# Expert accumulation for the non-TensorE picks moved from VectorE to a ScalarE multiply and a GpSimd add inside the gather loop

A Trainium2 kernel in raw Bass, reviewed for correctness before it was run.

## The reference

~~~python
import jax, jax.numpy as jnp
from jax import lax
import numpy as np
D_MODEL = 1024
BATCH = 1
SEQ = 512
DEPTH = 2
N_MIXERS = 2
N_A_LAYERS = (DEPTH + 1) // 2
N_B_LAYERS = DEPTH // 2
RMS_EPS = 1e-6
GLA_HEADS = 4
GLA_DK = D_MODEL // 2 // GLA_HEADS
GLA_DV = D_MODEL // GLA_HEADS
GLA_GATE_RANK = 16
GLA_TAU = 16.0
GLA_CHUNK = 64
GLA_IN = 2 * GLA_HEADS * GLA_DK + 2 * GLA_HEADS * GLA_DV + GLA_GATE_RANK
SWA_HEAD_DIM = 64
SWA_Q_HEADS = D_MODEL // SWA_HEAD_DIM
SWA_KV_HEADS = 2
SWA_GROUP = SWA_Q_HEADS // SWA_KV_HEADS
SWA_WINDOW = 128
SWA_BLOCK = 128
ROPE_THETA = 500000.0
ROPE_DIM = SWA_HEAD_DIM // 4
SWA_IN = (SWA_Q_HEADS + 2 * SWA_KV_HEADS) * SWA_HEAD_DIM
PEER_HEADS = 8
PEER_N_KEYS = 128
PEER_N_EXPERTS = PEER_N_KEYS * PEER_N_KEYS
PEER_QDIM = 128
PEER_HALF = PEER_QDIM // 2
PEER_TOPK = 16
PEER_TOKEN_BLOCK = 128
kernel_name = "hybrid_gla_swa_peer_trunk"
def rms_norm(t, gain):
    t32 = t.astype(jnp.float32)
    y = t32 * lax.rsqrt(jnp.mean(t32 * t32, axis=-1, keepdims=True) + RMS_EPS)
    return (y * gain.astype(jnp.float32)).astype(t.dtype)
def gla_mixer(h, w_in, w_alpha, b_alpha, norm_gain, w_out):
    B, S, _ = h.shape
    H, dk, dv, C = GLA_HEADS, GLA_DK, GLA_DV, GLA_CHUNK
    proj = h @ w_in
    q, k, v, r, lr = jnp.split(proj, [H * dk, 2 * H * dk, 2 * H * dk + H * dv, 2 * H * dk + 2 * H * dv], axis=-1)
    log_a = jax.nn.log_sigmoid((lr @ w_alpha + b_alpha).astype(jnp.float32)) / GLA_TAU
    nc = S // C
    def to_chunks(t, d):
        return t.astype(jnp.float32).reshape(B, nc, C, H, d).transpose(1, 0, 3, 2, 4)
    qc = to_chunks(q, dk) * (dk ** -0.5)
    kc = to_chunks(k, dk)
    vc = to_chunks(v, dv)
    gc = to_chunks(log_a, dk)
    causal = jnp.tril(jnp.ones((C, C), dtype=bool))
    def step(state, xs):
        qb, kb, vb, gb = xs
        b = jnp.cumsum(gb, axis=-2)
        b_last = b[..., -1:, :]
        q_dec = qb * jnp.exp(b)
        k_inv = kb * jnp.exp(-b)
        attn = jnp.where(causal, jnp.einsum('bhid,bhjd->bhij', q_dec, k_inv), 0.0)
        o = jnp.einsum('bhij,bhjv->bhiv', attn, vb) + jnp.einsum('bhid,bhdv->bhiv', q_dec, state)
        k_fwd = kb * jnp.exp(b_last - b)
        state = jnp.exp(b_last[..., 0, :])[..., None] * state + jnp.einsum('bhjd,bhjv->bhdv', k_fwd, vb)
        return state, o
    s0 = jnp.zeros((B, H, dk, dv), jnp.float32)
    _, o = lax.scan(step, s0, (qc, kc, vc, gc))
    o = o.transpose(1, 0, 3, 2, 4).reshape(B, S, H, dv)
    o = rms_norm(o, norm_gain).reshape(B, S, H * dv)
    o = o * jax.nn.silu(r.astype(jnp.float32))
    return o.astype(h.dtype) @ w_out
def apply_partial_rotary(t, cos, sin):
    half = ROPE_DIM // 2
    t32 = t.astype(jnp.float32)
    x1, x2, rest = t32[..., :half], t32[..., half:ROPE_DIM], t32[..., ROPE_DIM:]
    rot = jnp.concatenate([x1 * cos - x2 * sin, x2 * cos + x1 * sin, rest], axis=-1)
    return rot.astype(t.dtype)
def swa_mixer(h, positions, w_in, b_in, q_gain, k_gain, sinks, w_out, b_out):
    B, S, _ = h.shape
    Hq, Hkv, G, hd, BLK = SWA_Q_HEADS, SWA_KV_HEADS, SWA_GROUP, SWA_HEAD_DIM, SWA_BLOCK
    proj = h @ w_in + b_in
    q, k, v = jnp.split(proj, [Hq * hd, (Hq + Hkv) * hd], axis=-1)
    q = rms_norm(q.reshape(B, S, Hq, hd), q_gain)
    k = rms_norm(k.reshape(B, S, Hkv, hd), k_gain)
    v = v.reshape(B, S, Hkv, hd)
    inv_freq = ROPE_THETA ** (-jnp.arange(0, ROPE_DIM, 2, dtype=jnp.float32) / ROPE_DIM)
    ang = positions.astype(jnp.float32)[..., None] * inv_freq
    cos, sin = jnp.cos(ang)[:, :, None, :], jnp.sin(ang)[:, :, None, :]
    q = apply_partial_rotary(q, cos, sin)
    k = apply_partial_rotary(k, cos, sin)
    nb = S // BLK
    qb = q.reshape(B, nb, BLK, Hkv, G, hd)
    def with_prev(t):
        t = t.reshape(B, nb, BLK, Hkv, hd)
        prev = jnp.pad(t[:, :-1], ((0, 0), (1, 0), (0, 0), (0, 0), (0, 0)))
        return jnp.concatenate([prev, t], axis=2)
    kk, vv = with_prev(k), with_prev(v)
    scores = jnp.einsum('bnqhgd,bnkhd->bhgnqk', qb, kk).astype(jnp.float32) * (hd ** -0.5)
    rel = jnp.arange(BLK)[:, None] + BLK - jnp.arange(2 * BLK)[None, :]
    band = (rel >= 0) & (rel < SWA_WINDOW)
    key_pos = jnp.arange(nb)[:, None] * BLK + jnp.arange(2 * BLK)[None, :] - BLK
    mask = band[None] & (key_pos >= 0)[:, None, :]
    scores = jnp.where(mask, scores, -jnp.inf)
    sink = sinks.astype(jnp.float32).reshape(Hkv, G)[None, :, :, None, None]
    m = jnp.maximum(scores.max(axis=-1), sink)
    p = jnp.exp(scores - m[..., None])
    denom = p.sum(axis=-1) + jnp.exp(sink - m)
    p = p / denom[..., None]
    o = jnp.einsum('bhgnqk,bnkhd->bnqhgd', p.astype(vv.dtype), vv).reshape(B, S, Hq * hd)
    return o @ w_out + b_out
def peer_ffn(h, w_q, sub_keys, u, v):
    B, S, D = h.shape
    T = B * S
    K, BLK = PEER_TOPK, PEER_TOKEN_BLOCK
    xt = h.reshape(T // BLK, BLK, D)
    def block(xb):
        q = (xb @ w_q).reshape(BLK, PEER_HEADS, PEER_QDIM)
        s1 = jnp.einsum('thd,hkd->thk', q[..., :PEER_HALF], sub_keys[:, 0]).astype(jnp.float32)
        s2 = jnp.einsum('thd,hkd->thk', q[..., PEER_HALF:], sub_keys[:, 1]).astype(jnp.float32)
        v1, i1 = lax.top_k(s1, K)
        v2, i2 = lax.top_k(s2, K)
        cand = (v1[..., :, None] + v2[..., None, :]).reshape(BLK, PEER_HEADS, K * K)
        sc, ci = lax.top_k(cand, K)
        e = jnp.take_along_axis(i1, ci // K, axis=-1) * PEER_N_KEYS + jnp.take_along_axis(i2, ci % K, axis=-1)
        g = jax.nn.softmax(sc, axis=-1)
        ue = u[e]
        ve = v[e]
        a = jax.nn.gelu(jnp.einsum('thkd,td->thk', ue, xb).astype(jnp.float32), approximate=False) * g
        return jnp.einsum('thk,thkd->td', a.astype(xb.dtype), ve)
    return lax.map(block, xt).reshape(B, S, D)
def setup_inputs(seed: int = 0) -> dict:
    key = jax.random.key(seed)
    ks = jax.random.split(key, 20)
    f32 = jnp.float32
    D = D_MODEL
    def w(k, shape, fan_in):
        return jax.random.normal(k, shape, f32) * (fan_in ** -0.5)
    def gain(k, shape):
        return 1.0 + 0.02 * jax.random.normal(k, shape, f32)
    return {
        "x": jax.random.normal(ks[0], (BATCH, SEQ, D), f32),
        "positions": jnp.broadcast_to(jnp.arange(SEQ, dtype=jnp.int32), (BATCH, SEQ)),
        "ln_mix": gain(ks[1], (DEPTH, D)),
        "ln_ffn": gain(ks[2], (DEPTH, D)),
        "gla_w_in": w(ks[3], (N_A_LAYERS, D, GLA_IN), D),
        "gla_w_alpha": w(ks[4], (N_A_LAYERS, GLA_GATE_RANK, GLA_HEADS * GLA_DK), GLA_GATE_RANK),
        "gla_b_alpha": 0.1 * jax.random.normal(ks[5], (N_A_LAYERS, GLA_HEADS * GLA_DK), f32),
        "gla_norm": gain(ks[6], (N_A_LAYERS, GLA_HEADS, GLA_DV)),
        "gla_w_out": w(ks[7], (N_A_LAYERS, GLA_HEADS * GLA_DV, D), GLA_HEADS * GLA_DV),
        "swa_w_in": w(ks[8], (N_B_LAYERS, D, SWA_IN), D),
        "swa_b_in": 0.02 * jax.random.normal(ks[9], (N_B_LAYERS, SWA_IN), f32),
        "swa_q_norm": gain(ks[10], (N_B_LAYERS, SWA_HEAD_DIM)),
        "swa_k_norm": gain(ks[11], (N_B_LAYERS, SWA_HEAD_DIM)),
        "swa_sinks": 0.5 * jax.random.normal(ks[12], (N_B_LAYERS, SWA_Q_HEADS), f32),
        "swa_w_out": w(ks[13], (N_B_LAYERS, SWA_Q_HEADS * SWA_HEAD_DIM, D), SWA_Q_HEADS * SWA_HEAD_DIM),
        "swa_b_out": 0.02 * jax.random.normal(ks[14], (N_B_LAYERS, D), f32),
        "peer_w_q": w(ks[15], (DEPTH, D, PEER_HEADS * PEER_QDIM), D),
        "peer_keys": w(ks[16], (DEPTH, PEER_HEADS, 2, PEER_N_KEYS, PEER_HALF), PEER_HALF),
        "peer_u": w(ks[17], (DEPTH, PEER_N_EXPERTS, D), D),
        "peer_v": w(ks[18], (DEPTH, PEER_N_EXPERTS, D), D),
    }
def reference(x, positions, ln_mix, ln_ffn, gla_w_in, gla_w_alpha, gla_b_alpha, gla_norm, gla_w_out,
              swa_w_in, swa_b_in, swa_q_norm, swa_k_norm, swa_sinks, swa_w_out, swa_b_out,
              peer_w_q, peer_keys, peer_u, peer_v):
    h = x
    for layer in range(DEPTH):
        j = layer // N_MIXERS
        hn = rms_norm(h, ln_mix[layer])
        if layer % N_MIXERS == 0:
            mix = gla_mixer(hn, gla_w_in[j], gla_w_alpha[j], gla_b_alpha[j], gla_norm[j], gla_w_out[j])
        else:
            mix = swa_mixer(hn, positions, swa_w_in[j], swa_b_in[j], swa_q_norm[j], swa_k_norm[j],
                            swa_sinks[j], swa_w_out[j], swa_b_out[j])
        h = h + mix
        h = h + peer_ffn(rms_norm(h, ln_ffn[layer]), peer_w_q[layer], peer_keys[layer], peer_u[layer], peer_v[layer])
    return h
_drawn_inputs = setup_inputs
def setup_inputs(seed=0):
    import zlib
    import numpy as np
    out = dict(_drawn_inputs(seed))
    spreads = {}
    factors = {'ln_ffn': 8.0,
     'gla_norm': 5.104,
     'swa_b_in': 3.134,
     'swa_q_norm': 8.0,
     'swa_k_norm': 8.0,
     'swa_sinks': 148.375,
     'swa_b_out': 3.37,
     'peer_w_q': 3.1,
     'peer_keys': 3.089,
     'peer_u': 3.403,
     'peer_v': 3.084}
    for name, (base, spread) in spreads.items():
        noise = np.random.default_rng([zlib.crc32(name.encode()), seed]).standard_normal(out[name].shape)
        drawn = base * np.exp(spread * noise) if base else spread * noise
        out[name] = __import__('jax').numpy.asarray(drawn.astype(out[name].dtype))
    for name, factor in factors.items():
        out[name] = (out[name] * factor).astype(out[name].dtype)
    return out
~~~

## The kernel before

This version passed the check below.

Parts that the change does not touch are left out, as marked.

~~~python
from contextlib import ExitStack
from itertools import chain
import numpy as np
import concourse.bass as bass
from concourse import mybir
F32 = mybir.dt.float32
U32 = mybir.dt.uint32
I32 = mybir.dt.int32
ALU = mybir.AluOpType
ACT = mybir.ActivationFunctionType
AX = mybir.AxisListType.X
P = 128
D = 1024
SEQ = 512
BLOCKS = SEQ // P
KT = D // P
EPS = 1e-6
HEADS_A, DK, DV, CHUNK, RANK, TAU = 4, 128, 256, 64, 16, 16.0
HEADS_Q, HEADS_KV, HD, WINDOW = 16, 2, 64, 128
GROUP = HEADS_Q // HEADS_KV
ROPE_HALF = HD // 4 // 2
THETA = 500000.0
HEADS_P, KEYS, HALF, TOPK = 8, 128, 64, 16
EXPERTS = KEYS * KEYS
ROWS = 4
LISTED = ROWS * TOPK + (TOPK - ROWS) * ROWS
PICKS = HEADS_P * TOPK
BATCH = 8
ROUNDS = PICKS // BATCH
SLOTS = 9
STAGES = 2 * BLOCKS
STRIP = 256
STRIPS = (20, 13)
RESIDENT = 9
CUTS = 2
CUT = 8 // CUTS
STREAMED = tuple(s - RESIDENT for s in STRIPS)
PARTS = 4
PART = HEADS_P // PARTS
SAYS = ({11: "r", 15: "y", 16: "pq0", 17: "pq1", 18: "pq2", 19: "pq3"},
        {8: "y", 9: "pq0", 10: "pq1", 11: "pq2", 12: "pq3"})
DONE = [[SAYS[layer].get(n) for n in range(RESIDENT, STRIPS[layer])] for layer in range(2)]
FREED = [[e for event in events for e in [None] * (CUTS - 1) + [event]] for events in DONE]
GAIN_AT = (13 - RESIDENT, 10 - RESIDENT)
AHEAD, AHEAD_AT, REST_AT = 5, 10, 5
KEYS_AT = (16 - RESIDENT, 10 - RESIDENT)
BEAT = 1
BEATS = PICKS // BEAT
VECTOR = {
    "first": (
        ((),) * 2 + ((4,),) + ((),) + ((1, 4, 7),) + ((0, 2, 4, 6),) + ((1, 3, 5, 7),) * 2 +
        ((0, 2, 4, 6),) * 3 + ((1, 4, 7),) + ((2, 6),) + ((),) * 3),
    "gla": (
        ((1, 4, 7),) * 3 + ((0, 2, 4, 6),) + ((1, 4, 7),) * 2 + ((0, 2, 4, 6),) + ((1, 3, 5, 7),) +
        ((0, 3, 6),) + ((2, 6),) + ((1, 4),) + ((2, 6),) + ((4,),) + ((),) * 3),
    "swa": (
        ((1, 4, 7),) * 2 + ((0, 2, 4, 6),) + ((0, 4),) + ((1, 5),) + ((0, 3, 6),) + ((2, 6),) +
        ((1, 4, 7),) * 2 + ((2, 6),) + ((1, 3, 5, 7),) + ((0, 3, 6),) + ((),) * 4),
}
TENSOR = {kind: tuple(tuple(i for i in range(BATCH) if i not in v) for v in of) for kind, of in VECTOR.items()}
FOLD_AT = 14
def kind_of(s):
    return "first" if s == 0 else "gla" if s < BLOCKS - 1 else "swa"
def pick_number(s, r, i):
    return (s * ROUNDS + r) * BATCH + i
TURNED = [pick_number(s, r, i) for s in range(STAGES) for r in range(ROUNDS) for i in TENSOR[kind_of(s)][r]]
TURN_OF = {n: turn for turn, n in enumerate(TURNED)}
AT = {
    "gla": {
        "pe": {"hT": 7, "q0": 12, "q1": 24, "k0": 29, "k1": 38, "v0": 43, "v1": 45, "v2": 49, "v3": 52, "attn": 56,
               "r0": 56, "r1": 56, "r2": 60, "upd": 62, "r3": 62, "o0": 64, "o1": 64, "oT": 69, "out0": 71,
               "out1": 73, "out2": 76, "out3": 79, "h2T": 84, "pq0": 84, "sc0": 86, "pq1": 88, "sc1": 90, "pq2": 94,
               "sc2": 94, "pq3": 105, "sc3": 118},
        "act": {"sq": 6, "var": 8, "hT": 10, "lr": 28, "ln": 45, "decay": 49, "v": 56, "mask": 60, "silu": 66,
                "state1": 68, "osqrt": 68, "oT": 70, "x2": 83, "var2": 84, "h2T": 86, "ev0": 87, "ev1": 92, "ex0": 96,
                "ev2": 96, "ex1": 105, "ev3": 111, "ex2": 116, "ex3": 23},
        "dve": {"var": 8, "h": 9, "absx": 43, "b": 47, "qd": 53, "mask": 57, "state0": 65, "state1": 69, "o": 69,
                "x2": 84, "var2": 85, "h2": 85, "pick00": 91, "pick01": 93, "pick02": 93, "pick03": 93, "pick04": 93,
                "pick05": 93, "pick06": 97, "pick07": 98, "pick10": 98, "pick11": 101, "pick12": 101, "pick13": 101,
                "pick14": 102, "pick15": 107, "pick16": 107, "pick17": 107, "pick20": 112, "pick21": 112,
                "pick22": 112, "pick23": 114, "pick24": 114, "pick25": 115, "pick26": 121, "pick27": 127, "pick30": 1,
                "pick31": 1, "pick32": 13, "pick33": 13, "pick34": 13, "pick35": 16, "pick36": 24, "pick37": 24},
    },
    "swa": {
        "pe": {"hT": 4, "q0": 13, "q1": 16, "q2": 18, "q3": 22, "kv": 25, "qT": 32, "s0": 34, "s1": 38, "pT0": 42,
               "s2": 42, "o0": 49, "pT1": 51, "s3": 51, "o1": 58, "pT2": 61, "o2": 64, "pT3": 67, "o3": 68, "oT": 70,
# ... lines 87 to 98 left out
    },
    "first": {
        "pe": {"hT": 34, "q0": 37, "q1": 39, "k0": 43, "k1": 46, "v0": 54, "v1": 54, "v2": 60, "v3": 60, "attn": 61,
               "r0": 64, "r1": 66, "r2": 69, "upd": 70, "r3": 72, "o0": 74, "o1": 74, "oT": 76, "out0": 78,
# ... lines 103 to 114 left out
LATE_FROM = {"gla": ((3, 0), 3), "swa": ((3, 0), 3)}
LATE = {
# ... lines 117 to 126 left out
HEAD_START = {"pe": ["pq", "scores"], "act": ["pq", "gexp"], "dve": ["gshift", "experts"]}
LOWEST = -3.0e38
HIDDEN = -1e30
SELECT = {
# ... lines 131 to 134 left out
CHOSEN = {
# ... lines 136 to 139 left out
ATTEND = {
# ... lines 141 to 143 left out
EVENTS = {
# ... lines 145 to 159 left out
class Prep:
    def __init__(self, kind, p):
        self.kind, self.p = kind, p
        self.layer = 0 if kind == "gla" else 1
# ... lines 164 to 196 left out
def build(nc, x, positions, gain_mix, gain_ffn, strips0, strips1, w_lr, w_alpha, b_alpha, gla_gain,
# ... lines 198 to 200 left out
    h1 = nc.dram_tensor("h1", [SEQ, D], F32, kind="Internal").ap()
    with ExitStack() as ctx:
        def sb(name, shape, dt=F32):
            return ctx.enter_context(nc.sbuf_tensor(name, shape, dt))
        def sem(name):
            return ctx.enter_context(nc.semaphore(name))
        ring = sb("ring", [P, SLOTS, 2 * D])
        pick = sb("pick", [P, BLOCKS * PICKS], U32)
        gate = sb("gate", [P, BLOCKS * PICKS])
        h_now = sb("h_now", [P, D])
        dots = sb("dots", [P, SLOTS])
        gelu = sb("gelu", [P, SLOTS])
        coef = sb("coef", [P, SLOTS])
        diag = sb("diag", [P, 4, P])
        side = sb("side", [P, D])
        resident = sb("resident", [P, RESIDENT, KT, STRIP])
        stream = sb("stream", [P, KT, STRIP])
        arena = sb("arena", [P, 6144])
        xc = sb("xc", [P, D])
        actT = sb("actT", [P, KT, P])
        past = sb("past", [P, D])
# ... lines 222 to 230 left out
        ggla = sb("ggla", [P, KT])
        lrT = sb("lrT", [RANK, P])
        gqk = sb("gqk", [P, 2, HD])
        sink = sb("sink", [P, HEADS_Q])
        cosb = sb("cosb", [P, BLOCKS * ROPE_HALF])
        sinb = sb("sinb", [P, BLOCKS * ROPE_HALF])
        stat = sb("stat", [P, 6, HEADS_Q + HEADS_KV])
        mx = sb("mx", [P, 3, HEADS_Q])
        acc = ctx.enter_context(nc.psum_tensor("acc", [P, D], F32))
        ps = ctx.enter_context(nc.psum_tensor("ps", [P, 6, 512], F32))
        got = [sem(f"got{s}") for s in range(SLOTS)]
        used = [sem(f"used{s}") for s in range(SLOTS)]
        dotted = sem("dotted")
        gelued = sem("gelued")
        weighed = sem("weighed")
        diag_ready = sem("diag_ready")
        side_begun = sem("side_begun")
        side_folded = sem("side_folded")
        acc_taken = sem("acc_taken")
        stored = sem("stored")
        h_taken = sem("h_taken")
        said = {"pe": sem("pe_said"), "act": sem("act_said"), "dve": sem("dve_said")}
        chosen = {"pe": sem("pe_chosen"), "act": sem("act_chosen"), "dve": sem("dve_chosen")}
        own = {"pe": sem("pe_step"), "act": sem("act_step"), "dve": sem("dve_step"), "pool": sem("pool_step")}
        passed = {e: sem(e + "_passed") for e in own}
        x_loaded = sem("x_loaded")
        gain_loaded = sem("gain_loaded")
        small_loaded = sem("small_loaded")
        bias_loaded = sem("bias_loaded")
        res_loaded = [sem(f"res_loaded{i}") for i in range(RESIDENT)]
        slot_loaded = [sem(f"slot_loaded{c}") for c in range(CUTS)]
        ring_loaded = [sem(f"ring_loaded{i}") for i in range(SLOTS)]
        strip_used = sem("strip_used")
        consts_loaded = sem("consts_loaded")
# ... lines 265 to 269 left out
        N_CONST_LOADS, N_CONST_LATE = 3, 4
        N_CONST_MADE = 14
# ... lines 272 to 352 left out
        def pq0(prep):
            return 16 if prep.layer == 0 else 9
        def released(eng, n):
            eng.wait_ge(used[n % SLOTS], n // SLOTS + 1)
        def began_by(eng, who, event):
            eng.wait_ge(chosen[who], HEAD_START[who].index(event) + 1)
        def late_from(prep):
            return ((PARTS, 0), PARTS) if prep.first and prep.layer == 0 else LATE_FROM[prep.kind]
        def together(tail, prep_parts):
            tail, prep_parts = iter(tail), iter(prep_parts)
            a, b = next(tail, None), next(prep_parts, None)
            while a is not None or b is not None:
                if b is None or (a is not None and a <= b):
                    yield a
                    a = next(tail, None)
# ... lines 368 to 370 left out
        def beside(half, prep_parts):
            per = BATCH // BEAT
            done = 0
            def serve(until):
# ... lines 375 to 383 left out
        block = ctx.enter_context(nc.Block())
        @block.sync
        def _(sp):
            def freed(prep, n):
                event = FREED[prep.layer][n]
                if event is None:
                    sp.wait_ge(strip_used, prep.strips_used(n))
                else:
                    said_by(sp, "pe", prep, event)
            def load_block(prep):
                src = x if prep.layer == 0 else h1
                stage = prep.p + BLOCKS * prep.layer
                if stage == 1:
                    sp.wait_ge(side_begun, 1)
                elif stage:
                    released(sp, pick_number(stage - 1, 0, VECTOR[kind_of(stage - 1)][0][0]))
                if prep.layer == 1:
                    sp.wait_ge(stored, prep.p * 16 + 17)
                sp.dma_start(xc[:], src[prep.p * P:(prep.p + 1) * P, :]).then_inc(x_loaded, 16)
                if prep.layer == 0:
                    if stage:
                        said_by(sp, "pe", before(prep), "scores3")
                    sp.dma_start(walpha, w_alpha).then_inc(small_loaded, 16)
                else:
                    said_by(sp, "pe", before(prep), "scores3")
                    sp.dma_start(bias_q, b_in[:, 0:D]).then_inc(small_loaded, 16)
                    sp.dma_start(bias_kv, b_in[:, D:D + STRIP]).then_inc(small_loaded, 16)
            def load_kept(prep, n):
                sp.dma_start(resident[:, n].rearrange("p k c -> p (k c)"), strips[prep.layer][n])\
                  .then_inc(res_loaded[n], 16)
            def load_kept_ahead(prep):
                said_by(sp, "pe", before(prep), "v")
                for n in range(AHEAD):
                    released(sp, pick_number(BLOCKS - 2, AHEAD_AT + n - 1, 0))
                    load_kept(prep, n)
            def load_kept_rest(prep):
                said_by(sp, "pe", prep, "q")
                for n in range(AHEAD, RESIDENT):
                    released(sp, pick_number(BLOCKS - 1, REST_AT + n - AHEAD - 1, 0))
                    load_kept(prep, n)
            def load_streamed(prep):
                if prep.layer == 1:
                    said_by(sp, "pe", prep, "o3")
                    sp.dma_start(bias_out, b_out).then_inc(bias_loaded, 16)
                opening = prep.first and prep.layer == 0
                if opening:
                    for n in range(SLOTS):
                        sp.dma_start(ring[:, n, :], strips[0][RESIDENT + n]).then_inc(ring_loaded[n], 16)
                for n in range(STREAMED[prep.layer]):
                    if n == GAIN_AT[prep.layer]:
# ... lines 434 to 440 left out
                    for c in range(CUTS):
                        if opening and n < SLOTS:
                            break
                        if n > (SLOTS if opening else 0):
                            freed(prep, (n - 1) * CUTS + c)
                        elif not opening:
# ... lines 447 to 484 left out
            close(STAGES - 1, 1)
            sp.wait_ge(stored, 16 * STAGES + 1)
        @block.gpsimd
        def _(pool):
            step = Steps(pool, own["pool"], passed["pool"])
            made = [0]
            def const(ins):
                made[0] += 1
                ins.then_inc(consts_made, 1)
                pool.wait_ge(consts_made, made[0])
            const(pool.memset(ident[:], 0.0))
            const(pool.affine_select(out=ident[:], in_=ident[:], compare_op=ALU.not_equal, fill=1.0, base=0,
                                     pattern=[[-1, P]], channel_multiplier=1))
            const(pool.memset(causal[:], 1.0))
            const(pool.affine_select(out=causal[:], in_=causal[:], compare_op=ALU.is_ge, fill=0.0, base=0,
                                     pattern=[[1, P]], channel_multiplier=-1))
            const(pool.memset(causal[0:CHUNK, CHUNK:P], 0.0))
            const(pool.memset(band[:, 0:P], HIDDEN))
            const(pool.memset(band[:, P:2 * P], 0.0))
            const(pool.affine_select(out=band[:, P:2 * P], in_=band[:, P:2 * P], compare_op=ALU.is_ge, fill=HIDDEN,
                                     base=0, pattern=[[-1, P]], channel_multiplier=1))
            const(pool.memset(ones[:], 1.0))
            const(pool.memset(scan_keep[:], 1.0))
            const(pool.memset(scan_keep[:].rearrange("p (c t) -> p c t", t=CHUNK)[:, :, 0:1], 0.0))
            const(pool.iota(iota16[:], [[1, TOPK]], base=0, channel_multiplier=0,
                            allow_small_or_imprecise_dtypes=True))
            const(pool.memset(past[:], 0.0))
            for j in range(ROPE_HALF):
                f = float(np.float32(THETA) ** np.float32(-2.0 * j / (2 * ROPE_HALF)))
                last = pool.memset(invf[:, j:j + 1], f)
                if j < ROPE_HALF - 1:
                    step(last)
            const(last)
            assert made[0] == N_CONST_MADE
            def stage(s, prep, layer):
                for part in range(PARTS):
                    begin = part * PICKS // PARTS
                    if prep.first and layer == 0 and part == 0:
                        began_by(pool, "dve", "experts")
                        alone(pool, passed["pool"])
                        gathers(s, layer, begin, begin + TOPK)
                        begin += TOPK
                    said_by(pool, "dve", prep, f"experts{part}")
                    alone(pool, passed["pool"])
                    gathers(s, layer, begin, (part + 1) * PICKS // PARTS)
            def gathers(s, layer, begin, end):
                for i in range(begin, end):
                    n = s * PICKS + i
                    if n >= SLOTS:
                        released(pool, n - SLOTS)
                        alone(pool, passed["pool"])
                    elif SAYS[0].get(RESIDENT + n, "r") not in ("r", "y", "pq0"):
                        said_by(pool, "pe", Prep("gla", 0), SAYS[0][RESIDENT + n])
                        alone(pool, passed["pool"])
                    col = n - layer * BLOCKS * PICKS
                    pool.indirect_dma_start(
                        ring[:, n % SLOTS, :], None, tables[layer],
                        bass.IndirectOffsetOnAxis(ap=pick[:, col:col + 1], axis=0),
                    ).then_inc(got[n % SLOTS], 16)
            for s in range(BLOCKS):
                stage(s, Prep("gla", s), 0)
            for s in range(BLOCKS, STAGES):
                stage(s, Prep("swa", s - BLOCKS), 1)
        @block.vector
        def _(dve):
            step = Steps(dve, own["dve"], passed["dve"])
            def say(prep, event, ins):
                ins.then_inc(said["dve"], 1)
            def variance(prep, n, scale, event):
                v = stat[:, 1, 0:n]
                say(prep, event, dve.tensor_scalar(v, stat[:, 0, 0:n], scale, EPS, ALU.mult, ALU.add))
                said_by(dve, "dve", prep, event)
                return v
            def root(prep, n, v, sqrt_event):
# ... lines 559 to 562 left out
                step(dve.tensor_tensor(u, t, v, ALU.mult))
                step(dve.tensor_scalar(t, u, -0.5, 1.5, ALU.mult, ALU.add))
                step(dve.tensor_tensor(v, r, t, ALU.mult))
                return v
            def normed(prep, at):
# ... lines 568 to 573 left out
                for b, event in enumerate(("h_a", "h")):
                    half = slice(b * 512, (b + 1) * 512)
                    say(prep, event, dve.tensor_scalar(h[:, half], xc[:, half], r, None, ALU.mult))
            def gla(prep, at):
                step.restart()
# ... lines 579 to 648 left out
            def swa(prep, at):
                step.restart()
                yield from normed(prep, at)
                NH = HEADS_Q + HEADS_KV
# ... lines 653 to 767 left out
            def choose(prep, at, part, heads, ahead=False):
                H = len(heads)
# ... lines 770 to 825 left out
                def pairs():
# ... lines 827 to 853 left out
                    step(dve.scalar_tensor_tensor(b, b, float(ROWS * (TOPK - ROWS)), place[:, 1, hs], ALU.subtract,
                                                  ALU.max))
                def experts():
                    yield at[f"pick{part}6"]
                    if ahead:
                        began_by(dve, "act", "gexp")
                    else:
                        said_by(dve, "act", prep, f"gexp{part}")
                    step(dve.tensor_reduce(gsm[:, 0, hs], ef[:, 1, hs], AX, ALU.add))
                    step(dve.reciprocal(gsm[:, 1, hs], gsm[:, 0, hs]))
                    step(dve.tensor_tensor(
# ... lines 865 to 879 left out
                    step.settle()
                    step(dve.tensor_reduce(ef[:, :, hs].rearrange("p a h k -> p a (h k)"), hits, AX, ALU.add))
                    step(dve.scalar_tensor_tensor(ef[:, 0, hs], ef[:, 0, hs], float(KEYS), ef[:, 1, hs], ALU.mult,
                                                  ALU.add))
                    dve.tensor_copy(pick[:, cols], ef[:, 0, hs].rearrange("p h k -> p (h k)"))\
                       .then_inc(chosen["dve"], 1)
                return highest, next_highest, pairs, experts
            def preps(prep):
                return (gla if prep.kind == "gla" else swa)(prep, AT[prep.kind]["dve"])
            def take_h(s):
                dve.wait_ge(dotted, s * PICKS + 1)
                dve.tensor_copy(h_now[:], h_next).then_inc(h_taken, 1)
                dve.wait_ge(h_taken, s + 1)
                if isinstance(s, int) and s == 0:
                    dve.tensor_copy(side[:], xc[:]).then_inc(side_begun, 1)
                    dve.wait_ge(side_begun, 1)
            def serve(s, layer):
                vector = VECTOR[kind_of(s)]
                copied = kind_of(s) == "first"
                def add(r, i):
                    mine = vector[r]
                    n = pick_number(s, r, i)
                    dve.wait_ge(weighed, n + 1)
                    began = True
                    if i != mine[0]:
                        released(dve, pick_number(s, r, mine[mine.index(i) - 1]))
                    elif any(vector[:r]):
                        last = max(m for m in range(r) if vector[m])
                        released(dve, pick_number(s, last, vector[last][-1]))
                    elif not copied:
                        began = False
                        dve.wait_ge(side_folded, s + 1)
                    slot = n % SLOTS
                    dve.scalar_tensor_tensor(side[:], ring[:, slot, D:2 * D], coef[:, slot:slot + 1],
                                             (side if began else xc)[:], ALU.mult, ALU.add).then_inc(used[slot], 1)
                def part(r, picks):
                    for i in picks:
                        n = pick_number(s, r, i)
                        slot = n % SLOTS
                        dve.wait_ge(got[slot], n // SLOTS * 16 + 16)
                        dve.tensor_tensor_reduce(ring[:, slot, 0:D], ring[:, slot, 0:D], h_now[:], 1.0, 0.0, ALU.mult,
                                                 ALU.add, dots[:, slot:slot + 1]).then_inc(dotted, 1)
                        if i > 0 and i - 1 in vector[r]:
                            add(r, i - 1)
                        if i == 0 and r > 0 and BATCH - 1 in vector[r - 1]:
                            add(r - 1, BATCH - 1)
                return part
            def angles():
                dve.wait_ge(consts_late, 16 * N_CONST_LATE)
                step(dve.tensor_copy(posf, posi))
                for b in range(BLOCKS):
                    step.mark(dve.tensor_scalar(angle[:, 0, b, :], invf, posf[:, b:b + 1], None, ALU.mult))
                step.settle()
                TWO_PI = 2.0 * np.pi
                c1 = 6.28125
                c2 = float(np.float32(TWO_PI - c1) - np.float32(TWO_PI - c1) % np.float32(2.0 ** -20))
                c3 = float(TWO_PI - c1 - c2)
                ROUND = 1.5 * 2.0 ** 23
                PI = 3.1415925
                for w, turn in ((1, 0.0), (2, 0.25)):
                    a, k = angle[:, w], angle[:, 3]
                    step(dve.tensor_scalar(k, angle[:, 0], 1.0 / TWO_PI, turn, ALU.mult, ALU.add))
                    step(dve.tensor_scalar(k, k, ROUND, None, ALU.add))
                    step(dve.tensor_scalar(k, k, ROUND, None, ALU.subtract))
                    step(dve.scalar_tensor_tensor(a, k, -c1, angle[:, 0], ALU.mult, ALU.add))
                    step(dve.scalar_tensor_tensor(a, k, -c2, a, ALU.mult, ALU.add))
                    step(dve.scalar_tensor_tensor(a, k, -c3, a, ALU.mult, ALU.add))
                    step(dve.tensor_scalar(a, a, turn * TWO_PI, PI, ALU.add, ALU.min))
                    step.mark(dve.tensor_scalar(a, a, -PI, None, ALU.max))
                    step.settle()
                dve.memset(dots[:], 0.0).then_inc(consts_dve, 1)
            def stage(s, layer, pieces):
                take_h(s)
                beside(serve(s, layer), pieces)
            dve.wait_ge(consts_made, N_CONST_MADE)
            dve.sem_inc(dotted, 1)
            dve.sem_inc(side_folded, 1)
            rest = gla(Prep("gla", 0), opening("dve"))
            for piece in rest:
# ... lines 959 to 962 left out
                if piece in LATE["dve"].values():
                    break
            stage(0, 0, chain([piece], rest, gla(Prep("gla", 1), AT["first"]["dve"])))
            for s in range(1, BLOCKS - 1):
                stage(s, 0, together(tail(Prep("gla", s)), preps(Prep("gla", s + 1))))
            stage(BLOCKS - 1, 0, together(tail(Prep("gla", BLOCKS - 1)), preps(Prep("swa", 0))))
            for s in range(BLOCKS, STAGES - 1):
                stage(s, 1, together(tail(Prep("swa", s - BLOCKS)), preps(Prep("swa", s - (BLOCKS - 1)))))
            stage(STAGES - 1, 1, tail(Prep("swa", BLOCKS - 1)))
        @block.scalar
        def _(act):
# ... lines 974 to 1005 left out
            def gla(prep, at):
# ... lines 1007 to 1050 left out
                yield from select(prep, at)
            def swa(prep, at):
                step.restart()
                yield from normed(prep, at)
# ... lines 1055 to 1097 left out
            def select(prep, at):
# ... lines 1099 to 1111 left out
                if prep.first and prep.layer == 0:
                    yield at["ev0"]
                    began_by(act, "pe", "pq")
                    act.activation(pqT[:, 0, :], ps[:, 2, 0:P], ACT.Copy).then_inc(chosen["act"], 1)
                    said_by(act, "pe", prep, "pq0")
                    say(act.activation(pqT[:, 1, :], ps[:, 3, 0:P], ACT.Copy))
                    yield from turn_out(1)
                    began_by(act, "dve", "gshift")
# ... lines 1120 to 1134 left out
            def weigh(prep, at, j):
                yield at[f"ex{j}"]
                hs = slice(PART * j, PART * (j + 1))
                if prep.first and prep.layer == 0 and j == 0:
                    hs = slice(1, PART)
                said_by(act, "dve", prep, f"gshift{j}")
                act.activation(ef[:, 1, hs], ef[:, 0, hs], ACT.Exp).then_inc(chosen["act"], 1)
            def tail(prep):
                for j in range(late_from(prep)[1], PARTS):
                    yield from weigh(prep, AT[prep.kind]["act"], j)
            def preps(prep):
                return (gla if prep.kind == "gla" else swa)(prep, AT[prep.kind]["act"])
            def serve(s, layer):
                tensor = TENSOR[kind_of(s)]
                def part(r, picks):
                    for i in picks:
                        n = pick_number(s, r, i)
                        slot = n % SLOTS
                        act.wait_ge(dotted, n + 2)
                        act.activation(gelu[:, slot:slot + 1], dots[:, slot:slot + 1], ACT.Gelu).then_inc(gelued, 1)
                        act.wait_ge(gelued, n + 1)
                        col = n - layer * BLOCKS * PICKS
                        act.activation(coef[:, slot:slot + 1], gate[:, col:col + 1], ACT.Copy,
                                       scale=gelu[:, slot:slot + 1]).then_inc(weighed, 1)
                        if i not in tensor[r]:
                            continue
                        act.wait_ge(weighed, n + 1)
                        turn = TURN_OF[n]
                        if turn >= 4:
                            released(act, TURNED[turn - 4])
                        act.activation(diag[:, turn % 4, :], ident[:], ACT.Copy,
                                       scale=coef[:, slot:slot + 1]).then_inc(diag_ready, 1)
                return part
            def close(s, prep):
                if prep:
                    said_by(act, "pe", prep, "scores3")
                released(act, pick_number(s, ROUNDS - 1, BATCH - 1))
                act.wait_ge(stored, s * 16 + 1)
                for b in range(2):
                    act.activation(y_sb[:, b * 512:(b + 1) * 512], acc[:, b * 512:(b + 1) * 512],
                                   ACT.Copy).then_inc(acc_taken, 1)
            def stage(s, layer, prep, pieces):
                beside(serve(s, layer), pieces)
                close(s, prep)
# ... lines 1179 to 1183 left out
            for piece in rest:
# ... lines 1185 to 1189 left out
                if piece in LATE["act"].values():
                    break
            stage(0, 0, Prep("gla", 1), chain([piece], rest, gla(Prep("gla", 1), AT["first"]["act"])))
            for s in range(1, BLOCKS - 1):
                stage(s, 0, Prep("gla", s + 1), together(tail(Prep("gla", s)), preps(Prep("gla", s + 1))))
            stage(BLOCKS - 1, 0, Prep("swa", 0), together(tail(Prep("gla", BLOCKS - 1)), preps(Prep("swa", 0))))
            for s in range(BLOCKS, STAGES - 1):
                stage(s, 1, Prep("swa", s - (BLOCKS - 1)),
                      together(tail(Prep("swa", s - BLOCKS)), preps(Prep("swa", s - (BLOCKS - 1)))))
            stage(STAGES - 1, 1, None, tail(Prep("swa", BLOCKS - 1)))
        @block.tensor
        def _(pe):
# ... lines 1202 to 1223 left out
            def cut_done(n, c, ins):
                if n >= RESIDENT and c < CUTS - 1:
                    used_up(ins)
            def left(prep, n, bank, side):
                w = strip(prep, n)
                for c in range(2):
# ... lines 1230 to 1288 left out
            def gla(prep, at):
# ... lines 1290 to 1352 left out
                yield from select(prep, at)
            def swa(prep, at):
                yield from normed(prep, at)
                for n in range(4):
# ... lines 1357 to 1408 left out
            def spread_gain(prep):
                pe.wait_ge(gain_loaded, (prep.p + prep.layer * BLOCKS) * 16 + 16)
                for b in range(2):
                    i = pe.matmul(ps[:, 2 + b, :], ones[0:1, :], ffn_gain[:, b * 512:(b + 1) * 512], start=True,
                                  stop=True)
                say(i)
            def select(prep, at):
# ... lines 1416 to 1430 left out
                for j in range(PARTS):
                    yield at[f"pq{j}"]
                    ahead = prep.first and prep.layer == 0 and j == 0
                    say(first_head(prep) if ahead else query(prep, j))
                    yield at[f"sc{j}"]
                    if j == 0:
                        pe.wait_ge(keys_loaded, (prep.p + prep.layer * BLOCKS) * 16 + 16)
                    said_by(pe, "act", prep, f"pq{j}")
                    if j == 1 and prep.first and prep.layer == 0:
                        began_by(pe, "dve", "gshift")
                    if j >= 2:
                        said_by(pe, "dve", prep, f"seen{j - 2}")
                    for half in range(2):
                        rows = slice(half * HALF, (half + 1) * HALF)
                        for h in range(1 if ahead else 0, PART):
                            i = pe.matmul(ps[:, (4, 0)[j % 2] + half, h * KEYS:(h + 1) * KEYS],
                                          pqT[rows, PART * j + h, :], keysT[rows, PART * j + h, :], start=True,
                                          stop=True)
                    say(i)
            def preps(prep):
                return (gla if prep.kind == "gla" else swa)(prep, AT[prep.kind]["pe"])
            def serve(s, layer):
                tensor = TENSOR[kind_of(s)]
                def part(r, picks):
                    if r == FOLD_AT and picks[0] == 0:
                        fold(s, VECTOR[kind_of(s)])
                    for i in picks:
                        if i not in tensor[r]:
                            continue
                        n = pick_number(s, r, i)
                        slot, turn = n % SLOTS, TURN_OF[n]
                        pe.wait_ge(diag_ready, turn + 1)
                        for b in range(2):
                            m = pe.matmul(acc[:, b * 512:(b + 1) * 512], diag[:, turn % 4, :],
                                          ring[:, slot, D + b * 512:D + (b + 1) * 512],
                                          start=(r == 0 and i == tensor[0][0]), stop=True, skip_group_check=True)
                        m.then_inc(used[slot], 1)
                return part
            def fold(s, vector):
                last = max(r for r in range(ROUNDS) if vector[r])
                released(pe, pick_number(s, last, vector[last][-1]))
                for b in range(2):
                    m = pe.matmul(acc[:, b * 512:(b + 1) * 512], ident[:], side[:, b * 512:(b + 1) * 512],
                                  start=False, stop=True, skip_group_check=True)
                m.then_inc(side_folded, 1)
            def stage(s, layer, pieces):
                pe.wait_ge(acc_taken, s * 2 + 1)
                beside(serve(s, layer), pieces)
# ... lines 1479 to 1481 left out
            for piece in rest:
                if piece in LATE["pe"].values():
                    break
            stage(0, 0, chain([piece], rest, gla(Prep("gla", 1), AT["first"]["pe"])))
            for s in range(1, BLOCKS - 1):
                stage(s, 0, preps(Prep("gla", s + 1)))
            stage(BLOCKS - 1, 0, preps(Prep("swa", 0)))
            for s in range(BLOCKS, STAGES - 1):
                stage(s, 1, preps(Prep("swa", s - (BLOCKS - 1))))
            stage(STAGES - 1, 1, ())
def in_strips(w):
    n = w.shape[1] // STRIP
    return w.reshape(KT, P, n, STRIP).transpose(2, 1, 0, 3).reshape(n, P, KT * STRIP)
def kernel(x, positions, ln_mix, ln_ffn, gla_w_in, gla_w_alpha, gla_b_alpha, gla_norm, gla_w_out, swa_w_in, swa_b_in,
# ... lines 1496 to 1527 left out
    args = [nc.dram_tensor(k, v.shape, mybir.dt.from_np(v.dtype), kind="ExternalInput").ap()
            for k, v in arrays.items()]
    out = nc.dram_tensor("out_0", [SEQ, D], F32, kind="ExternalOutput").ap()
# ... lines 1531 to 1534 left out
~~~

## The change

The picks that TensorE does not accumulate used to be scaled and added into `side` by VectorE. ScalarE now scales the gathered `v` row in place by `coef`, and GpSimd adds it to `side` just before it gathers again into that ring slot. This relieves VectorE, which keeps the dot products and the preparation of the next block. The table of such picks becomes `ADDED`, thinner and more regular, and a new semaphore `multiplied` hands rows from ScalarE to GpSimd.

~~~diff
--- before.py
+++ after.py
@@ -45,27 +45,22 @@
 AHEAD, AHEAD_AT, REST_AT = 5, 10, 5
 KEYS_AT = (16 - RESIDENT, 10 - RESIDENT)
 BEAT = 1
 BEATS = PICKS // BEAT
-VECTOR = {
-    "first": (
-        ((),) * 2 + ((4,),) + ((),) + ((1, 4, 7),) + ((0, 2, 4, 6),) + ((1, 3, 5, 7),) * 2 +
-        ((0, 2, 4, 6),) * 3 + ((1, 4, 7),) + ((2, 6),) + ((),) * 3),
-    "gla": (
-        ((1, 4, 7),) * 3 + ((0, 2, 4, 6),) + ((1, 4, 7),) * 2 + ((0, 2, 4, 6),) + ((1, 3, 5, 7),) +
-        ((0, 3, 6),) + ((2, 6),) + ((1, 4),) + ((2, 6),) + ((4,),) + ((),) * 3),
-    "swa": (
-        ((1, 4, 7),) * 2 + ((0, 2, 4, 6),) + ((0, 4),) + ((1, 5),) + ((0, 3, 6),) + ((2, 6),) +
-        ((1, 4, 7),) * 2 + ((2, 6),) + ((1, 3, 5, 7),) + ((0, 3, 6),) + ((),) * 4),
+ADDED = {
+    "first": ((),) * 3 + ((2, 6),) + ((1, 4, 7),) * 7 + ((2, 6),) + ((),) * 4,
+    "gla": ((1, 4, 7),) * 11 + ((2, 6),) + ((),) * 4,
+    "swa": ((1, 4, 7),) * 11 + ((),) * 5,
 }
-TENSOR = {kind: tuple(tuple(i for i in range(BATCH) if i not in v) for v in of) for kind, of in VECTOR.items()}
+TENSOR = {kind: tuple(tuple(i for i in range(BATCH) if i not in v) for v in of) for kind, of in ADDED.items()}
 FOLD_AT = 14
 def kind_of(s):
     return "first" if s == 0 else "gla" if s < BLOCKS - 1 else "swa"
 def pick_number(s, r, i):
     return (s * ROUNDS + r) * BATCH + i
 TURNED = [pick_number(s, r, i) for s in range(STAGES) for r in range(ROUNDS) for i in TENSOR[kind_of(s)][r]]
 TURN_OF = {n: turn for turn, n in enumerate(TURNED)}
+ADDED_PICKS = [n for n in range(STAGES * PICKS) if n not in TURN_OF]
 AT = {
     "gla": {
         "pe": {"hT": 7, "q0": 12, "q1": 24, "k0": 29, "k1": 38, "v0": 43, "v1": 45, "v2": 49, "v3": 52, "attn": 56,
                "r0": 56, "r1": 56, "r2": 60, "upd": 62, "r3": 62, "o0": 64, "o1": 64, "oT": 69, "out0": 71,
@@ -242,8 +237,9 @@
         used = [sem(f"used{s}") for s in range(SLOTS)]
         dotted = sem("dotted")
         gelued = sem("gelued")
         weighed = sem("weighed")
+        multiplied = sem("multiplied")
         diag_ready = sem("diag_ready")
         side_begun = sem("side_begun")
         side_folded = sem("side_folded")
         acc_taken = sem("acc_taken")
@@ -395,9 +391,9 @@
                 stage = prep.p + BLOCKS * prep.layer
                 if stage == 1:
                     sp.wait_ge(side_begun, 1)
                 elif stage:
-                    released(sp, pick_number(stage - 1, 0, VECTOR[kind_of(stage - 1)][0][0]))
+                    released(sp, pick_number(stage - 1, 0, ADDED[kind_of(stage - 1)][0][0]))
                 if prep.layer == 1:
                     sp.wait_ge(stored, prep.p * 16 + 17)
                 sp.dma_start(xc[:], src[prep.p * P:(prep.p + 1) * P, :]).then_inc(x_loaded, 16)
                 if prep.layer == 0:
@@ -526,11 +522,32 @@
                         begin += TOPK
                     said_by(pool, "dve", prep, f"experts{part}")
                     alone(pool, passed["pool"])
                     gathers(s, layer, begin, (part + 1) * PICKS // PARTS)
+            def add(n):
+                s, at = divmod(n, PICKS)
+                r, i = divmod(at, BATCH)
+                added = ADDED[kind_of(s)]
+                pool.wait_ge(multiplied, ADDED_PICKS.index(n) + 1)
+                began = True
+                if i != added[r][0]:
+                    released(pool, pick_number(s, r, added[r][added[r].index(i) - 1]))
+                elif any(added[:r]):
+                    last = max(m for m in range(r) if added[m])
+                    released(pool, pick_number(s, last, added[last][-1]))
+                elif kind_of(s) == "first":
+                    pool.wait_ge(side_begun, 1)
+                else:
+                    began = False
+                    pool.wait_ge(side_folded, s + 1)
+                slot = n % SLOTS
+                pool.tensor_tensor(side[:], ring[:, slot, D:2 * D], (side if began else xc)[:],
+                                   ALU.add).then_inc(used[slot], 1)
             def gathers(s, layer, begin, end):
                 for i in range(begin, end):
                     n = s * PICKS + i
+                    if n >= SLOTS and n - SLOTS not in TURN_OF:
+                        add(n - SLOTS)
                     if n >= SLOTS:
                         released(pool, n - SLOTS)
                         alone(pool, passed["pool"])
                     elif SAYS[0].get(RESIDENT + n, "r") not in ("r", "y", "pq0"):
@@ -893,37 +910,15 @@
                 if isinstance(s, int) and s == 0:
                     dve.tensor_copy(side[:], xc[:]).then_inc(side_begun, 1)
                     dve.wait_ge(side_begun, 1)
             def serve(s, layer):
-                vector = VECTOR[kind_of(s)]
-                copied = kind_of(s) == "first"
-                def add(r, i):
-                    mine = vector[r]
-                    n = pick_number(s, r, i)
-                    dve.wait_ge(weighed, n + 1)
-                    began = True
-                    if i != mine[0]:
-                        released(dve, pick_number(s, r, mine[mine.index(i) - 1]))
-                    elif any(vector[:r]):
-                        last = max(m for m in range(r) if vector[m])
-                        released(dve, pick_number(s, last, vector[last][-1]))
-                    elif not copied:
-                        began = False
-                        dve.wait_ge(side_folded, s + 1)
-                    slot = n % SLOTS
-                    dve.scalar_tensor_tensor(side[:], ring[:, slot, D:2 * D], coef[:, slot:slot + 1],
-                                             (side if began else xc)[:], ALU.mult, ALU.add).then_inc(used[slot], 1)
                 def part(r, picks):
                     for i in picks:
                         n = pick_number(s, r, i)
                         slot = n % SLOTS
                         dve.wait_ge(got[slot], n // SLOTS * 16 + 16)
                         dve.tensor_tensor_reduce(ring[:, slot, 0:D], ring[:, slot, 0:D], h_now[:], 1.0, 0.0, ALU.mult,
                                                  ALU.add, dots[:, slot:slot + 1]).then_inc(dotted, 1)
-                        if i > 0 and i - 1 in vector[r]:
-                            add(r, i - 1)
-                        if i == 0 and r > 0 and BATCH - 1 in vector[r - 1]:
-                            add(r - 1, BATCH - 1)
                 return part
             def angles():
                 dve.wait_ge(consts_late, 16 * N_CONST_LATE)
                 step(dve.tensor_copy(posf, posi))
@@ -1155,11 +1150,13 @@
                         act.wait_ge(gelued, n + 1)
                         col = n - layer * BLOCKS * PICKS
                         act.activation(coef[:, slot:slot + 1], gate[:, col:col + 1], ACT.Copy,
                                        scale=gelu[:, slot:slot + 1]).then_inc(weighed, 1)
+                        act.wait_ge(weighed, n + 1)
                         if i not in tensor[r]:
+                            v = ring[:, slot, D:2 * D]
+                            act.activation(v, v, ACT.Copy, scale=coef[:, slot:slot + 1]).then_inc(multiplied, 1)
                             continue
-                        act.wait_ge(weighed, n + 1)
                         turn = TURN_OF[n]
                         if turn >= 4:
                             released(act, TURNED[turn - 4])
                         act.activation(diag[:, turn % 4, :], ident[:], ACT.Copy,
@@ -1452,9 +1449,9 @@
             def serve(s, layer):
                 tensor = TENSOR[kind_of(s)]
                 def part(r, picks):
                     if r == FOLD_AT and picks[0] == 0:
-                        fold(s, VECTOR[kind_of(s)])
+                        fold(s, ADDED[kind_of(s)])
                     for i in picks:
                         if i not in tensor[r]:
                             continue
                         n = pick_number(s, r, i)
~~~

## The check

The check is the build for the chip, then a run in the instruction-level simulator with its race detector on. The run must end, and the outputs must be finite and agree with the reference within bounds. The ways it can end:

A. it passes
B. a data race: two accesses to the same memory (SBUF, PSUM or DRAM) that nothing orders, a PSUM bank conflict among them
C. a semaphore race: a wait that different increments can meet, or an increment or clear that is not ordered with a wait and can change what the wait sees
D. deadlock or hang: instructions wait on each other for ever, whether the build finds the cycle, the simulator stops, or the run times out
E. NaN or inf turns up in an output or on the way
F. wrong values: finite, but they differ from the reference by more than the check allows
G. a read of memory that was never written or still holds another tile's data, or an access out of bounds
H. the build refuses the kernel: no space, an operand or instruction that the hardware rules do not allow, or a check of the builder such as low-precision accumulation
I. the chip stops the program with an error

## The review, before the run

**Ring slot, upper half.** ScalarE rewrites `ring[:, slot, D:2 * D]` after `act.wait_ge(dotted, n + 2)`. VectorE raises that count only after waiting on `got[slot]`, so the row has landed. `act.wait_ge(weighed, n + 1)` now precedes both branches, so `coef` is complete. GpSimd waits on `multiplied`, adds, and raises `used[slot]`. Then `released(pool, n - SLOTS)` precedes the next gather into the slot. VectorE touches only `0:D`, and TensorE skips these picks.

**`multiplied` counts.** Only ScalarE raises it, once per added pick in pick order. `ADDED_PICKS.index(n) + 1` is the same order. Totals are 25 + 2·35 + 5·33 = 260 for both sides.

**Every add runs, and inside its stage.** The last added pick is 11·8+6 = 94 for "first" and "gla", and 10·8+7 = 87 for "swa". They are added at gathers 103 and 96, below 128. Each `ADDED` row has 16 rounds. Pick 0 of every stage stays on TensorE, so the `start` flag still falls on `tensor[0][0]`.

**`used`.** It is raised once per pick, by TensorE or GpSimd. The gather of n+9 waits for n, so increments on one slot are ordered.

**`side`.**
- Stage 0: VectorE copies `xc`, and the first add (pick 26) waits on `side_begun`.
- Later stages: the first add waits for `side_folded` at s+1. With VectorE's opening `sem_inc`, that is the fold of stage s−1. That `sem_inc` reaches the fold through `dotted`, `diag_ready` and TensorE, so the two increments are ordered although the waiter is now another engine.
- Consecutive adds wait on the previous add's `used`.
- The fold waits for the last added pick.

**`xc`.** From stage 1 on, GpSimd reads it once per stage, at pick 1 (gather 10). The next load waits on `ADDED[...][0][0]` = 1 of that stage. Stage 1's load waits on `side_begun`, and the empty first row of "first" is never indexed. VectorE's earlier writes to `xc` reach GpSimd through `dotted` and `multiplied`.

**`dots`, `gelu`, `coef` reuse.** Pick n+9 rewrites them only after its gather, which follows release of n. For added picks that release follows `multiplied`.

**Deadlock.**
- GpSimd already waited for pick n−9 before gather n. The add now stands at that point and needs only ScalarE's progress on that pick plus earlier adds, and for the first add of a stage `side_folded` or `side_begun`.
- Adds for 87..94 sit behind `experts3`, which VectorE finishes by beat 24 in the shown "gla" table. The fold at pick 112 comes after gather 103 in dependency.
- The `xc` load needs gather 9, hence TensorE's pick 0. The first TensorE events are at beat 4 ("swa") and 7 ("gla").
- VectorE no longer waits for `weighed`, so its coupling to ScalarE loosens from one or two picks to nine.
- Some picks turned from vector to tensor. This could close a cycle where VectorE waits for a TensorE event at a later beat, or TensorE for VectorE about ten beats later. The visible "gla" entries have no such pair: `mask` 57 after `attn` 56, `x2` 84 after `out3` 79, `h2T` 84 with `h2` 85.

**Operands and numerics.** All GpSimd operands are SBUF fp32 `[128, 1024]`. GpSimd has no PSUM access, as the Trainium skill's GPSIMD Engine Reference says, and none is used. The product is rounded once before the add. `ACT.Copy` with a `coef` scale was already in use.

**Least trust.** VectorE lost its waits on `weighed` and `side_folded`. Those also told it how far ScalarE and TensorE had gone. An arena buffer reused without its own semaphore could have leaned on them. VectorE still learns of release through `got`, nine picks late, and the visible preparation steps use explicit `said_by` and `began_by` waits. The unshown "first" and "swa" beats and arena views keep some risk.

A 0.82, B 0.06, C 0.02, D 0.05, E 0.005, F 0.02, G 0.005, H 0.015, I 0.005

Forecast: A.

## The result

The version passed the check. It also gave the right result on a Trainium2 chip.

## An earlier try

An earlier version of this change was refused by the build:

~~~text
ValueError: I-613: Engine Pool is invalid for TensorScalarPtr instruction. Must be DVE. A scalar_tensor_tensor runs only on the Vector engine (DVE), and the compiler refuses the program. Use nc.vector.scalar_tensor_tensor
  line 560, in _: stage(s, Prep("gla", s), 0)
  line 523, in stage: gathers(s, layer, begin, (part + 1) * PICKS // PARTS)
  line 547, in gathers: add(n - SLOTS)
  line 541, in add: pool.scalar_tensor_tensor(side[:], ring[:, slot, D:2 * D], coef[:, slot:slot + 1],
~~~

From that version to this one:

~~~diff
--- before.py
+++ after.py
@@ -53,18 +53,19 @@
 }
 TENSOR = {kind: tuple(tuple(i for i in range(BATCH) if i not in v) for v in of) for kind, of in ADDED.items()}
 FOLD_AT = 14
 def kind_of(s):
     return "first" if s == 0 else "gla" if s < BLOCKS - 1 else "swa"
 def pick_number(s, r, i):
     return (s * ROUNDS + r) * BATCH + i
 TURNED = [pick_number(s, r, i) for s in range(STAGES) for r in range(ROUNDS) for i in TENSOR[kind_of(s)][r]]
 TURN_OF = {n: turn for turn, n in enumerate(TURNED)}
+ADDED_PICKS = [n for n in range(STAGES * PICKS) if n not in TURN_OF]
 AT = {
     "gla": {
         "pe": {"hT": 7, "q0": 12, "q1": 24, "k0": 29, "k1": 38, "v0": 43, "v1": 45, "v2": 49, "v3": 52, "attn": 56,
                "r0": 56, "r1": 56, "r2": 60, "upd": 62, "r3": 62, "o0": 64, "o1": 64, "oT": 69, "out0": 71,
                "out1": 73, "out2": 76, "out3": 79, "h2T": 84, "pq0": 84, "sc0": 86, "pq1": 88, "sc1": 90, "pq2": 94,
                "sc2": 94, "pq3": 105, "sc3": 118},
         "act": {"sq": 6, "var": 8, "hT": 10, "lr": 28, "ln": 45, "decay": 49, "v": 56, "mask": 60, "silu": 66,
                 "state1": 68, "osqrt": 68, "oT": 70, "x2": 83, "var2": 84, "h2T": 86, "ev0": 87, "ev1": 92, "ex0": 96,
                 "ev2": 96, "ex1": 105, "ev3": 111, "ex2": 116, "ex3": 23},
@@ -231,18 +232,19 @@
         stat = sb("stat", [P, 6, HEADS_Q + HEADS_KV])
         mx = sb("mx", [P, 3, HEADS_Q])
         acc = ctx.enter_context(nc.psum_tensor("acc", [P, D], F32))
         ps = ctx.enter_context(nc.psum_tensor("ps", [P, 6, 512], F32))
         got = [sem(f"got{s}") for s in range(SLOTS)]
         used = [sem(f"used{s}") for s in range(SLOTS)]
         dotted = sem("dotted")
         gelued = sem("gelued")
         weighed = sem("weighed")
+        multiplied = sem("multiplied")
         diag_ready = sem("diag_ready")
         side_begun = sem("side_begun")
         side_folded = sem("side_folded")
         acc_taken = sem("acc_taken")
         stored = sem("stored")
         h_taken = sem("h_taken")
         said = {"pe": sem("pe_said"), "act": sem("act_said"), "dve": sem("dve_said")}
         chosen = {"pe": sem("pe_chosen"), "act": sem("act_chosen"), "dve": sem("dve_chosen")}
         own = {"pe": sem("pe_step"), "act": sem("act_step"), "dve": sem("dve_step"), "pool": sem("pool_step")}
@@ -519,33 +521,33 @@
                         gathers(s, layer, begin, begin + TOPK)
                         begin += TOPK
                     said_by(pool, "dve", prep, f"experts{part}")
                     alone(pool, passed["pool"])
                     gathers(s, layer, begin, (part + 1) * PICKS // PARTS)
             def add(n):
                 s, at = divmod(n, PICKS)
                 r, i = divmod(at, BATCH)
                 added = ADDED[kind_of(s)]
-                pool.wait_ge(weighed, n + 1)
+                pool.wait_ge(multiplied, ADDED_PICKS.index(n) + 1)
                 began = True
                 if i != added[r][0]:
                     released(pool, pick_number(s, r, added[r][added[r].index(i) - 1]))
                 elif any(added[:r]):
                     last = max(m for m in range(r) if added[m])
                     released(pool, pick_number(s, last, added[last][-1]))
                 elif kind_of(s) == "first":
                     pool.wait_ge(side_begun, 1)
                 else:
                     began = False
                     pool.wait_ge(side_folded, s + 1)
                 slot = n % SLOTS
-                pool.scalar_tensor_tensor(side[:], ring[:, slot, D:2 * D], coef[:, slot:slot + 1],
-                                          (side if began else xc)[:], ALU.mult, ALU.add).then_inc(used[slot], 1)
+                pool.tensor_tensor(side[:], ring[:, slot, D:2 * D], (side if began else xc)[:],
+                                   ALU.add).then_inc(used[slot], 1)
             def gathers(s, layer, begin, end):
                 for i in range(begin, end):
                     n = s * PICKS + i
                     if n >= SLOTS and n - SLOTS not in TURN_OF:
                         add(n - SLOTS)
                     if n >= SLOTS:
                         released(pool, n - SLOTS)
                         alone(pool, passed["pool"])
                     elif SAYS[0].get(RESIDENT + n, "r") not in ("r", "y", "pq0"):
@@ -1143,21 +1145,23 @@
                     for i in picks:
                         n = pick_number(s, r, i)
                         slot = n % SLOTS
                         act.wait_ge(dotted, n + 2)
                         act.activation(gelu[:, slot:slot + 1], dots[:, slot:slot + 1], ACT.Gelu).then_inc(gelued, 1)
                         act.wait_ge(gelued, n + 1)
                         col = n - layer * BLOCKS * PICKS
                         act.activation(coef[:, slot:slot + 1], gate[:, col:col + 1], ACT.Copy,
                                        scale=gelu[:, slot:slot + 1]).then_inc(weighed, 1)
+                        act.wait_ge(weighed, n + 1)
                         if i not in tensor[r]:
+                            v = ring[:, slot, D:2 * D]
+                            act.activation(v, v, ACT.Copy, scale=coef[:, slot:slot + 1]).then_inc(multiplied, 1)
                             continue
-                        act.wait_ge(weighed, n + 1)
                         turn = TURN_OF[n]
                         if turn >= 4:
                             released(act, TURNED[turn - 4])
                         act.activation(diag[:, turn % 4, :], ident[:], ACT.Copy,
                                        scale=coef[:, slot:slot + 1]).then_inc(diag_ready, 1)
                 return part
             def close(s, prep):
                 if prep:
                     said_by(act, "pe", prep, "scores3")
~~~

## Why

The check passed, so the orderings below held under the race detector. The slips named with them were not run; the earlier try got no further than the build.

**The split of the multiply-add.** The earlier try put `pool.scalar_tensor_tensor` on GpSimd, and the build refused it: "Must be DVE". The present version divides the work. ScalarE scales the row with `act.activation(v, v, ACT.Copy, scale=coef[:, slot:slot + 1])`, and GpSimd does a plain `tensor_tensor` add, which the build accepted.

**The semaphore had to change with the split.** The earlier try waited on `pool.wait_ge(weighed, n + 1)`, which by the code is enough while GpSimd itself reads `coef` (that version never ran). ScalarE now rewrites the row after `weighed` rises, so that old wait would let GpSimd read the row during the rewrite (not run). `pool.wait_ge(multiplied, ADDED_PICKS.index(n) + 1)` waits for the rewrite itself.

The index counts only added picks: 25 + 2·35 + 5·33 = 260. ScalarE raises `multiplied` once for each, in the same order. Waiting for `n + 1` on this semaphore would ask for 27 at the first add, which stands before gather 35, where ScalarE can have raised it at most three times (picks 26, 30 and 33): a deadlock (not run).

**`coef` within ScalarE.** `act.wait_ge(weighed, n + 1)` moved above the branch, so both readers of `coef` come after its write has completed. The Trainium skill's page "VectorE: DVE Perf Modes" reports a ScalarE accumulator output read stale as the next instruction's `scale` when no wait stands between. The wait closes the same kind of gap here.

**Ring slots.** GpSimd raises `used[slot]` with its add, and `released(pool, n - SLOTS)` stands between that add and the new gather. VectorE's write of `0:D` is behind `dotted`, which ScalarE awaited before `multiplied`. Pick n+9 on a slot cannot start before pick n is released, so each `used` count has one possible source at a time.

**`side`.** Each add after the first of its stage waits for the previous add's `used`. In stage s ≥ 1 the first add waits for `side_folded` at s + 1, which is VectorE's opening increment plus s folds. Stage 0 waits for `side_begun`. The fold waits for the last added pick.

**Adds finish in time.** The add of pick p stands before gather p + 9. The last added picks are 94, 94 and 87, so the adds stand at gathers 103, 103 and 96 of the same stage.

The fold stands before TensorE's pick 112. Reaching gather 103 needs releases only up to pick 93, all earlier than the fold, so no cycle forms.

Had a table ended at pick 113, its add at gather 122 would stand behind gather 121. Gather 121 needs TensorE's pick 112, which stands behind the fold, and the fold would wait for pick 113: a deadlock. In the last stage an added pick of 119 or more would have no later gather to run its add (not run).

**`xc`.** From stage 1 on, GpSimd reads it for pick 1, before gather 10. SP loads the next block only after `released(sp, pick_number(stage - 1, 0, ADDED[kind_of(stage - 1)][0][0]))`, which is pick 1. Gather 9 comes first and needs TensorE's pick 0. TensorE's pick 0 precedes TensorE's first preparation event in the visible tables, so the new dependence closes no cycle there.

**What is not settled.** VectorE lost its waits on `weighed` and `side_folded`. The pass shows that nothing simulated depended on them. Which of the omitted arena reuses and beat tables would have been exposed by other beats is unknown. Whether the split changed any rounding was not shown; the outputs stayed within the bounds.

## On a chip

This version also gave the right result on a Trainium2 chip, so nothing about correctness on that run is open; other runs and timings are not shown. The Trainium skill's "GPSIMD Engine Reference" says program order alone does not order instructions across the eight GpSimd cores, and the code waits on `used` between adds, each of which reads the same partitions it writes.

## The review in hindsight

The forecast was right. The deciding steps were the count of `multiplied` (260 on both sides, in one order), the placing of the last adds at gathers 103 and 96, and the chain of waits on `side`. The review also noticed that the `xc` load now depends on TensorE's pick 0 through gather 9, a link that the older VectorE path did not have, and checked it against the first TensorE beats.

One step is thin. Under operands, the review closed the legality question with memory space, dtype and shape: "All GpSimd operands are SBUF fp32 `[128, 1024]`". It did not ask whether GpSimd has the instruction at all. The earlier try shows that this was the question on which a version really failed: `scalar_tensor_tensor` met the same memory and dtype conditions and was refused. For `tensor_tensor` the answer is favourable, and the GpSimd page already cited describes such an add.

Its doubt about the removed VectorE waits was fair, and its 0.06 for a data race fits what the printed lines leave unseen.

## What to carry to other kernels

When an operation moves to another engine, first check that this engine has the instruction; memory space and dtype are not enough, as the refused `scalar_tensor_tensor` shows. When one fused step is split over two engines, the consumer needs a wait that covers the new middle step, since a wait on the old producer's increment from before that step does not cover it, and the count of a semaphore that only some items raise must be numbered over those items. When deferred work rides in another loop, compute the trip at which the last item runs and compare it with the point where the sum is consumed.
